# A change to a kernel

A Trainium2 kernel in raw Bass. Each change is traced through the code before it is run; then its result is given, and at the end why.

## The inputs

From the reference program:

~~~python
D_MODEL = 1024
BATCH = 1
SEQ = 2048
DEPTH = 1
MLA_HEADS = 8
MLA_Q_RANK = 256
MLA_KV_RANK = 128
MLA_NOPE_DIM = 64
MLA_ROPE_DIM = 32
MLA_QK_DIM = MLA_NOPE_DIM + MLA_ROPE_DIM
MLA_V_DIM = 64
MLA_WIDTH = MLA_HEADS * MLA_V_DIM
DSA_HEADS = 8
DSA_KV_HEADS = 2
DSA_HEAD_DIM = 64
DSA_WIDTH = DSA_HEADS * DSA_HEAD_DIM
DSA_ROT_DIM = DSA_HEAD_DIM // 4
IDX_HEADS = 8
IDX_DIM = 32
IDX_ROT_DIM = IDX_DIM // 4
INDEX_TOPK_MAX = 256
ROPE_THETA = 500000.0
Q_BLOCK = 128
NORM_EPS = 1e-6
IN_SPLITS = (
    MLA_Q_RANK, MLA_KV_RANK, MLA_ROPE_DIM, MLA_WIDTH,
    DSA_HEADS * DSA_HEAD_DIM, DSA_KV_HEADS * DSA_HEAD_DIM,
    DSA_KV_HEADS * DSA_HEAD_DIM, DSA_WIDTH,
    IDX_HEADS * IDX_DIM, IDX_DIM, IDX_HEADS,
    D_MODEL, D_MODEL,
)
D_IN = sum(IN_SPLITS)
N_MIXERS = 4
EPS = 1e-6
NEG = -1e30
BIG = 1e30
T5_BUCKETS = 32
T5_MAX_DIST = 128
ATTN_HEADS = 16
HEAD_DIM = D_MODEL // ATTN_HEADS
KV_HEADS = 4
GQA = ATTN_HEADS // KV_HEADS
SWA_WINDOW = 128
RWKV_HEAD = 64
def setup_inputs(seed=0):
    out = dict(first_inputs(seed))
    for name, value in second_inputs(seed + 1).items():
        if name != "x":
            out[name + "_2"] = value
    return out
def setup_inputs(seed=0):
    import zlib
    import numpy as np
    out = dict(_drawn_inputs(seed))
    spreads = {}
    factors = {'norm_gain': 8.0,
     'b_merge': 8.0,
     'mla_q_norm': 8.0,
     'mla_kv_norm': 8.0,
     'mla_q_gain': 8.0,
     'mla_k_gain': 8.0,
     'dsa_q_gain': 8.0,
     'dsa_k_gain': 8.0,
     'norm_g_2': 5.798,
     'a_sinks_2': 64.0}
    for name, (base, spread) in spreads.items():
        noise = np.random.default_rng([zlib.crc32(name.encode()), seed]).standard_normal(out[name].shape)
        drawn = base * np.exp(spread * noise) if base else spread * noise
        out[name] = __import__('jax').numpy.asarray(drawn.astype(out[name].dtype))
    for name, factor in factors.items():
        out[name] = (out[name] * factor).astype(out[name].dtype)
    return out
~~~

## The kernel

This version passes the check below. Parts that the changes do not touch are left out, as marked.

~~~python
import math
from contextlib import ExitStack
import numpy as np
import concourse.bass as bass
from concourse import mybir
from concourse.alu_op_type import AluOpType as ALU
F32 = mybir.dt.float32
F32R = mybir.dt.float32r
BF16 = mybir.dt.bfloat16
I32 = mybir.dt.int32
ACT = mybir.ActivationFunctionType
AX = mybir.AxisListType
P = 128
T = 2048
# ... lines 15 to 20 left out
H = 8
QK, NOPE, ROPE_M = 96, 64, 32
HD = 64
KV = 2
IDX = 32
# ... lines 26 to 32 left out
WH, WKV, WG = 16, 4, 4
# ... lines 34 to 51 left out
    def __call__(self, name, shape, dtype=F32):
# ... lines 53 to 91 left out
def stage_front(nc, sem, ident, a, h_dram, qkT, qbT, kbT, qiT, kiT, va, vb, wi, bias, mla):
# ... lines 93 to 96 left out
    S = 4
    stores_of = lambda z: 96 if BLOCKS[z % 6] == 5 else 32
    stored_until = lambda z: sum(stores_of(y) for y in range(z % S, z, S))
    with ExitStack() as c:
        sb = lambda n, s, d=F32: c.enter_context(nc.sbuf_tensor(f"b_{n}", s, d))
# ... lines 102 to 110 left out
        cc = sb("cc", [P, 416])
        pm = sb("pm", [P, 2, M_W])
        ch = sb("ch", [P, 3, P], F32R)
# ... lines 114 to 147 left out
        bias.start(sem, c, p_u[0:WH, 2, 0:3 * P])
# ... lines 149 to 159 left out
        t_stored = sem("b_t_stored", S)
# ... lines 161 to 173 left out
        def rotate(ops, eng, x, table, t, tmp, done):
# ... lines 175 to 181 left out
            eng.drain()
            ops.tensor_tensor(x, tmp[:, 0, 0:n, 0:rd], tmp[:, 1, 0:n, 0:rd], ALU.add).then_inc(done, 1)
        @block.sync
        def _(sp):
# ... lines 186 to 230 left out
            for n in range(n_slots + 1):
                i, s = divmod(n, 12)
                if n == 12 * NT + 1:
                    sp.wait_ge(projected, 3 * NT)
                    for z in range(6 * 4 - S, 6 * 4):
                        sp.wait_ge(t_stored[z % S], stored_until(z) + stores_of(z))
# ... lines 237 to 247 left out
            for z in range(6 * NT - S, 6 * NT):
                sp.wait_ge(t_stored[z % S], stored_until(z) + stores_of(z))
            sp.wait_ge(v_stored, 32 * NT)
        @block.scalar
        def _(act):
# ... lines 253 to 261 left out
            def evacuate(t, x):
# ... lines 263 to 265 left out
                if x == 0:
# ... lines 267 to 273 left out
                    nc.scalar.activation(wi_all[:, t], p[:, 416 + IDX:416 + IDX + H], ACT.Copy,
                                         scale=H ** -0.5 * IDX ** -0.5).then_inc(wi_made, 1)
# ... lines 276 to 294 left out
            def turn(use):
# ... lines 296 to 299 left out
                if kind == "X":
# ... lines 301 to 303 left out
                    for x in range(4):
                        k = 4 * j + x
                        last = nc.scalar.activation(xh[:, t % 2, k], src[:, x * P:(x + 1) * P], ACT.Copy,
                                                    scale=gain[:, k:k + 1])
# ... lines 308 to 313 left out
                else:
                    z = place(t, j)
                    if z >= S:
                        act.wait_ge(t_stored[z % S], stored_until(z))
# ... lines 318 to 320 left out
            def read_up(t, u):
# ... lines 322 to 327 left out
                if u < 2:
                    nc.scalar.activation(qk[:, t % 2, 4 * QK * u:4 * QK * (u + 1)], p[:, 0:4 * QK], ACT.Copy,
                                         scale=rs1[:, t, 0:1]).then_inc(q_up, 1)
# ... lines 331 to 333 left out
                nc.scalar.activation(heads(t)[:, H + 4 * b:H + 4 * b + 4, 0:NOPE], kv[:, :, 0:NOPE],
                                     ACT.Copy, scale=rs1[:, t, 1:2]).then_inc(q_up, 1)
                if t >= 1 and b == 0:
                    act.wait_ge(v_stored, 32 * t)
                nc.scalar.activation(vv[:, 4 * b:4 * b + 4, 0], kv[:, :, NOPE:], ACT.Copy,
                                     scale=rs1[:, t, 1:2]).then_inc(v_hi, 1)
# ... lines 340 to 366 left out
            def round_up():
                act.wait_ge(const_in, 16 * 5)
                for n in range(n_w, n_raw):
# ... lines 370 to 372 left out
                    nc.scalar.activation(dst, src, ACT.Copy, scale=c_gain[:, k:k + 1]).then_inc(w_hi, 1)
# ... lines 374 to 400 left out
        def _(dve):
            def mean_x(t):
                dve.wait_ge(squared, t + 1)
                nc.vector.tensor_scalar(ms[:, t:t + 1], ss[:, t:t + 1], 1.0 / D, EPS, ALU.mult,
                                        ALU.add).then_inc(meaned, 1)
            def norm_x(t):
                dve.wait_ge(rooted, t + 1)
                nc.vector.reciprocal(rs[:, t:t + 1], sd[:, t:t + 1])
                dve.drain()
                nc.vector.tensor_scalar(xt[:, t % 2], xt[:, t % 2], rs[:, t:t + 1], None, ALU.mult)\
                    .then_inc(x_normed, 1)
            def turn(use):
# ... lines 413 to 423 left out
                elif kind == "C":
                    dve.wait_ge(c_hi, t + 1)
                    nc.vector.tensor_tensor(cl[:], src[:, 0:3 * P].rearrange("p (k t) -> p k t", t=P),
                                            ch[:].bitcast(F32), ALU.subtract).then_inc(done, 1)
# ... lines 428 to 456 left out
            def means(t):
# ... lines 458 to 463 left out
                dve.drain()
# ... lines 465 to 467 left out
                nc.vector.tensor_scalar(ms2[:, 16:26], st2[:, 16:26], 1.0 / HD, EPS, ALU.mult,
                                        ALU.add).then_inc(meaned2, 1)
            def norms(t):
                dve.wait_ge(rooted2, t + 1)
                nc.vector.reciprocal(rs2[:], sd2[:])
                dve.drain()
# ... lines 474 to 532 left out
        def _(pool):
            g = nc.gpsimd
            def angle_tables():
# ... lines 536 to 538 left out
                pool.drain()
                g.tensor_tensor(ang, pos[:].unsqueeze(2).broadcast_to([P, NT, NF]),
                                freq[:].unsqueeze(1).broadcast_to([P, NT, NF]), ALU.mult)
                pool.drain()
                for which, quarter in ((0, 0.25), (1, 0.0)):
                    g.tensor_scalar(turns, ang, 1 / TWO_PI, quarter, ALU.mult, ALU.add)
                    pool.drain()
                    g.tensor_scalar(turns, turns, ROUNDER, None, ALU.add)
                    pool.drain()
                    g.tensor_scalar(turns, turns, ROUNDER, None, ALU.subtract)
                    pool.drain()
                    part = cos2[:].rearrange("p t f -> p (t f)")[:, 0:NT * NF].rearrange("p (t f) -> p t f", f=NF)
                    src = ang
                    for value in (PI_A, PI_B, PI_C):
                        g.tensor_scalar(part, turns, -value, None, ALU.mult)
                        pool.drain()
                        g.tensor_tensor(red[:, which], part, src, ALU.add)
                        pool.drain()
                        src = red[:, which]
                    if quarter:
                        g.tensor_scalar(red[:, which], red[:, which], math.pi / 2, None, ALU.add)
                        pool.drain()
# ... lines 561 to 585 left out
            def rotate_index(t):
# ... lines 587 to 591 left out
                pool.drain()
            def gains(t):
# ... lines 594 to 603 left out
                pool.drain()
                rotate(g, pool, head_b(t)[:, :, 0:ROT_D], 1, t, rot_p, roped_p)
                pool.drain()
            pool.dma_start(pos_i[:], a["positions_p"]).then_inc(pos_in, 16)
            g.memset(ident[:], 0.0)
            pool.drain()
# ... lines 610 to 627 left out
        def _(pe):
# ... lines 629 to 651 left out
            def project(t, x, part):
                use, w = 3 * t + x, PARTS[x][1]
                if part == 0:
# ... lines 655 to 657 left out
                    if use >= 2:
# ... lines 659 to 661 left out
                        elif read % 3 == 1:
# ... lines 663 to 672 left out
            def up_project(t, u):
# ... lines 674 to 676 left out
                if t == 0:
                    pe.wait_ge(w_lo, 3 * KD + (2 if u < 2 else 3))
                    if u == 2:
                        bias.wait_read(pe)
# ... lines 681 to 686 left out
                if u < 2:
                    s = slice(4 * QK * u, 4 * QK * (u + 1))
                    for k in range(2):
                        last = mm3(nc.tensor, p_u[:, use % 3, 0:4 * QK], (ch[:, k], cl[:, k]),
                                   (uqs[0][:, k, s], uqs[1][:, k, s]), start=k == 0, stop=k == 1)
                else:
                    s = slice(GT * (u - 2), GT * (u - 1))
                    last = mm3(nc.tensor, p_u[:, use % 3], (ch[:, 2], cl[:, 2]), (ukvs[0][:, s], ukvs[1][:, s]),
# ... lines 695 to 697 left out
            turn(("X", 0, 0))
            turn(("X", 0, 1))
            for n in range(n_slots):
# ... lines 701 to 703 left out
                if n == 9:
                    bias.tensor(pe)
# ... lines 706 to 709 left out
class Attention:
# ... lines 711 to 717 left out
    packed = True
    batched = False
# ... lines 720 to 724 left out
    def pool_unit(self, pool, n): ...
    def wait_bias(self, dve, n, s): ...
    def act_sub(self, act, n, s, shift): ...
    def shift_made(self, dve, n, shift): ...
# ... lines 729 to 733 left out
    def least_max(self, n, s):
        return -3e38
def schedule(units, behind, lead, output_late, batched):
    steps, late = [], []
    blocks = 0
    for n in range(len(units) + behind):
        m = n - behind
        s_steps = []
        if n < len(units):
            for s in range(4):
                keys = units[n]["keys"][s]
                for c, k0 in enumerate(range(0, keys, GT)):
                    s_steps.append(("S", n, s, c, k0, min(GT, keys - k0), k0 + GT >= keys))
        b_steps = [("B", m, i, j, s0) for i, (j, s0) in enumerate(units[m]["blocks"])] + [("V", m)] if m >= 0 else []
        pending = []
        def take_scores():
            nonlocal pending
            step = s_steps.pop(0)
            steps.append(step)
            steps.extend(pending)
            pending = []
            if step[6] and not batched:
                pending = [("E", n, step[2])]
            elif step[6] and step[2] == 3:
                pending = [("E", n, s) for s in range(4)]
        for _ in range(min(lead, len(s_steps))):
            take_scores()
        total, rest = len(b_steps), len(s_steps)
        for x in range(total):
            steps.append(b_steps[x])
            blocks += steps[-1][0] == "B"
            while late and late[0][1] <= blocks:
                steps.append(("O", late.pop(0)[0]))
            while s_steps and (rest - len(s_steps)) * total < (x + 1) * rest:
                take_scores()
        while s_steps:
            take_scores()
        steps += pending
        if m >= 0:
            late.append((m, blocks + output_late))
    return steps + [("O", n) for n, _ in late]
def stage_attention(nc, sem, tag, ident, layer, space):
    units = layer.units
    R, S = layer.depth, layer.split_ring
    steps = schedule(units, R - 1, layer.lead, layer.output_late,
                     layer.batched)
    n_b = [sum(len(u["blocks"]) for u in units[:n]) for n in range(len(units) + 1)]
    A = layer.score_banks
    B = 6 - A
    ring = lambda n, place: (n_b[n] + n + place) % B
    n_sub = lambda n, s: 4 * n + s
    with ExitStack() as c:
        sb = lambda n, s, d=F32: space(f"{tag}_{n}", s, d)
        probs = [layer.place_probs(space, r) for r in range(R)]
# ... lines 788 to 793 stand in the diff
        inv = sb("inv", [P, 2, 4])
        spread = sb("spread", [P, 2, GT])
        halves = sb("halves", [P, 2, GT])
        lower = sb("lower", [HD, GT])
        ot = sb("ot", [HD, 2, GT])
        p_s = c.enter_context(nc.psum_tensor(f"{tag}_p_s", [P, A, GT], F32))
        p_t = c.enter_context(nc.psum_tensor(f"{tag}_p_t", [P, B, GT], F32))
        p_o = c.enter_context(nc.psum_tensor(f"{tag}_p_o", [P, 2, GT], F32))
        scored, moved, shifted, exped, turned, hi_done, lo_done, multiplied, inverted, inv_turned, spread_done, weighed, out_done = (
            sem(f"{tag}_{n}") for n in ("scored", "moved", "shifted", "exped", "turned", "hi_done",
                                        "lo_done", "multiplied", "inverted", "inv_turned", "spread_done",
                                        "weighed", "out_done"))
        stored, lowered = sem(f"{tag}_stored", 2), sem(f"{tag}_lowered")
        n_s = [sum(-(-k // GT) for u in units[:n] for k in u["keys"]) for n in range(len(units) + 1)]
        output_read = weighed if layer.packed else out_done
        layer.setup(nc, sem, space, dict(exped=exped, inverted=inverted, multiplied=multiplied, moved=moved,
                                            lo_done=lo_done, n_b=n_b, n_s=n_s, stored=stored))
        block = c.enter_context(nc.Block())
        @block.sync
        def _(sp):
            ahead = layer.ahead
            for n in range(ahead):
                layer.load(sp, n)
            for n in range(len(units)):
                if n + ahead < len(units):
                    layer.load(sp, n + ahead)
                if n >= 1:
                    sp.wait_ge(out_done, n)
                    sp.dma_start(layer.store(n - 1), ot[:, (n - 1) % 2]).then_inc(stored[(n - 1) % 2], 16)
                layer.sync_unit(sp, n)
            n = len(units) - 1
            sp.wait_ge(out_done, n + 1)
            sp.dma_start(layer.store(n), ot[:, n % 2]).then_inc(stored[n % 2], 16)
            for p in range(2):
                sp.wait_ge(stored[p], 16 * len(range(p, len(units), 2)))
            layer.sync_end(sp)
        @block.tensor
        def _(pe):
            layer.pe_start(pe)
            i = 0
            behind = []
            def multiply():
                n, place, j, s0 = behind.pop(0)
                b = n_b[n] + place
                if place == 0:
                    layer.wait_values(pe, n)
# ... lines 840 to 843 left out
                v, last = layer.values(n, j), place == len(units[n]["blocks"]) - 1
                hi, lo = th[:, b % S, s0 * P:GT], tl[:, b % S, s0 * P:GT]
                if layer.packed:
# ... lines 847 to 855 left out
            def wait_bank(n, place):
# ... lines 857 to 860 left out
                if r - n_b[m] - m == len(units[m]["blocks"]):
# ... lines 862 to 864 left out
            for step in steps:
                if step[0] == "S":
                    _, n, s, ch, k0, w, last = step
                    if s == 0 and ch == 0:
                        layer.wait_scores(pe, n)
                    if i >= A:
                        pe.wait_ge(moved, i - A + 1)
                    layer.scores(p_s[:, i % A, 0:w], n, s, k0, w).then_inc(scored, 1)
                    i += 1
                elif step[0] == "B":
                    _, n, place, j, s0 = step
                    if place == 0:
                        pe.wait_ge(exped, n_sub(n, 3) + 1)
                    wait_bank(n, place)
                    for s in range(s0, 4):
                        last = nc.tensor.transpose(p_t[:, ring(n, place), s * P:(s + 1) * P],
                                                   probs[n % R][:, s, j * P:(j + 1) * P], ident[:])
                    last.then_inc(turned, 1)
                    behind.append((n, place, j, s0))
                    if len(behind) > layer.lag:
                        multiply()
                elif step[0] == "V":
                    n = step[1]
                    place = len(units[n]["blocks"])
                    wait_bank(n, place)
                    pe.wait_ge(inverted, n + 1)
                    for s in range(4):
                        last = nc.tensor.transpose(p_t[:, ring(n, place), s * P:(s + 1) * P],
                                                   inv[:, n % 2, s:s + 1].broadcast_to([P, P]), ident[:])
                    last.then_inc(inv_turned, 1)
            while behind:
                multiply()
        @block.vector
        def _(dve):
            layer.dve_start(dve)
            i = 0
            for step in steps:
                if step[0] == "S":
                    _, n, s, ch, k0, w, last = step
                    if ch == 0:
                        layer.wait_bias(dve, n, s)
                        if n >= R and s == 0:
                            dve.wait_ge(turned, n_b[n - R + 1])
                    dve.wait_ge(scored, i + 1)
                    nc.vector.tensor_tensor_reduce(
                        out=probs[n % R][:, s, k0:k0 + w], in0=p_s[:, i % A, 0:w],
# ... lines 911 to 935 stand in the diff
                    if b >= S:
                        dve.wait_ge(multiplied, b - S + 1)
                    dve.wait_ge(hi_done, b + 1)
                    nc.vector.tensor_tensor(tl[:, b % S, s0 * P:GT], p_t[:, ring(n, place), s0 * P:GT],
                                            th[:, b % S, s0 * P:GT].bitcast(F32),
                                            ALU.subtract).then_inc(lo_done, 1)
                    if place == 0:
                        dve.wait_ge(exped, n_sub(n, 3) + 1)
                        layer.add_sinks(dve, n, sums[:, n % R])
                        if n >= 2:
                            dve.wait_ge(inv_turned, n - 1)
                        nc.vector.reciprocal(inv[:, n % 2], sums[:, n % R]).then_inc(inverted, 1)
                elif step[0] == "O":
                    n = step[1]
                    dve.wait_ge(multiplied, n_b[n + 1])
                    dve.wait_ge(spread_done, n + 1)
                    if not layer.packed:
                        if n >= 2:
                            dve.wait_ge(stored[n % 2], 16 * (n // 2))
                        nc.vector.tensor_tensor(ot[:, n % 2], p_o[0:HD, n % 2], spread[0:HD, n % 2],
                                                ALU.mult).then_inc(out_done, 1)
                        continue
                    if n >= 2:
                        dve.wait_ge(out_done, n - 1)
                    nc.vector.tensor_tensor(halves[:, n % 2], p_o[:, n % 2], spread[:, n % 2],
                                            ALU.mult).then_inc(weighed, 1)
        @block.scalar
        def _(act):
            layer.act_start(act)
            for step in steps:
                if step[0] == "E":
                    _, n, s = step
                    act.wait_ge(shifted, n + 1 if layer.batched else n_sub(n, s) + 1)
                    x = probs[n % R][:, s, 0:units[n]["keys"][s]]
                    layer.act_sub(act, n, s, shift[:, n % R, s:s + 1])
                    if n >= R and s == 0:
                        act.wait_ge(inverted, n - R + 1)
                    nc.scalar.activation(x, x, ACT.Exp, bias=shift[:, n % R, s:s + 1], scale=layer.scale,
                                         accum_out=sums[:, n % R, s:s + 1]).then_inc(exped, 1)
                elif step[0] == "B":
                    _, n, place, j, s0 = step
                    b = n_b[n] + place
                    act.wait_ge(turned, b + 1)
                    if b >= S:
                        act.wait_ge(multiplied, b - S + 1)
                    nc.scalar.activation(th[:, b % S, s0 * P:GT], p_t[:, ring(n, place), s0 * P:GT],
                                         ACT.Copy).then_inc(hi_done, 1)
                elif step[0] == "V":
                    n = step[1]
                    act.wait_ge(inv_turned, n + 1)
                    if n >= 2:
                        act.wait_ge(output_read, n - 1)
                    nc.scalar.activation(spread[:, n % 2], p_t[:, ring(n, len(units[n]["blocks"]))],
                                         ACT.Copy).then_inc(spread_done, 1)
# ... lines 990 to 1007 stand in the diff
    def __init__(self, nc, qkT, va, oT, bias_job, at, lo_odd):
        self.nc, self.qkT, self.va, self.oT, self.bias_job, self.at = nc, qkT, va, oT, bias_job, at
        self.of = [(h, NG - 1 - g if h % 2 else g) for h in range(H) for g in range(NG)]
        self.units = [dict(keys=[P * (NG * g + s + 1) for s in range(4)],
                           blocks=[(j, max(0, j - 4 * g)) for j in range(4 * g + 4)])
                      for _, g in self.of]
        pairs = {("hi", 0): at, ("hi", 1): at + 7 * H_HALF // 4, ("lo", 0): at + H_HALF, ("lo", 1): lo_odd}
        self.q, self.k = ([[nc.alloc_sbuf_tensor_at(f"mla_{x}_{half}{p}", [QK, T], F32R,
                                                    offset=pairs[half, p] + H_HALF // 8 * z) for p in range(2)]
                           for half in ("hi", "lo")] for z, x in enumerate("qk"))
        self.v = nc.alloc_sbuf_tensor_at("mla_v", [P, 2, NT, P], F32R, offset=at + H_HALF // 4)
        self.first_in = [nc.alloc_semaphore(name=f"mla_first_in{g}") for g in range(NG)]
    def place_probs(self, space, r):
        return self.nc.alloc_sbuf_tensor_at(f"mla_probs{r}", [P, 4, T], F32,
                                            offset=self.at + (5 * r + 2) * H_HALF // 4 - r * H_HALF // 2)
    def setup(self, nc, sem, space, sems):
        sb = lambda n, s, d=F32: space(f"mla_{n}", s, d)
        self.sems = sems
        self.none = sb("none", [P, GT])
        self.causal = sb("causal", [P, GT])
        self.in_ = sem("mla_in", 2)
        self.bias_made = sem("mla_bias_made")
        self.bias_job.start_spread(sem)
    def pool_start(self, pool):
# ... lines 1032 to 1034 left out
        pool.drain()
# ... lines 1036 to 1053 left out
    def load_unit(self, sp, n):
# ... lines 1055 to 1059 left out
        elif g == 0:
# ... lines 1061 to 1077 left out
    def scores(self, out, n, s, k0, w):
        p, t = n // NG % 2, self.of[n][1] * 4 + s
        q = [x[p][:, t * P:(t + 1) * P] for x in self.q]
        k = [x[p][:, k0:k0 + w] for x in self.k]
        return mm3(self.nc.tensor, out, q, k, start=True, stop=True)
    def bias(self, n, s, k0, w):
        if k0 + w == self.units[n]["keys"][s]:
            return self.causal[:, GT - w:GT]
        return self.none[:, 0:w]
# ... lines 1087 to 1093 left out
HALVINGS = 10
# ... lines 1095 to 1100 left out
H_HALF = NT * KD * P * 4
# ... lines 1102 to 1105 left out
def index_steps(tiles, chunks):
# ... lines 1107 to 1114 left out
    steps, given = [("W", 0), ("W", 1)], 0
    def give(count):
        nonlocal given
        for _ in range(min(count, total - given)):
            u, k = divmod(given, KD)
            steps.append(("G", u, k))
            given += 1
            chunk, g = order[u]
            if k == KD - 1:
                if (chunk, g) == (0, NG - 1):
                    steps.append(("W", 2))
                elif (chunk, g) == (2, 1):
                    steps.append(("W", 3))
                elif g == 0 and 3 <= chunk < len(gate_chunks()) - 1:
                    steps.append(("W", chunk + 1))
    passed = 0
    for n, t in enumerate(tiles + [None]):
        before, after = tiles[n - 1] if n else None, tiles[n - 2] if n >= 2 else None
# ... lines 1133 to 1144 left out
        for place, _, step in sorted(marks):
# ... lines 1146 to 1154 left out
    steps.append(("R", tiles[-1]))
# ... lines 1156 to 1164 left out
        sb = lambda n, s, d=F32: space(f"i_{n}", s, d)
# ... lines 1166 to 1198 left out
def stage_index(nc, sem, ident, given, space, mask, gates, after):
    with ExitStack() as c:
        sb = lambda n, s, d=F32: space(f"i_{n}", s, d)
# ... lines 1202 to 1209 left out
        bias = sb("bias", [P, T], BF16)
        halves = sb("halves", [P, HALVINGS + 1])
# ... lines 1212 to 1231 left out
        stored, w_hi, w_split, filled, evacuated = (
            sem(f"i_{n}") for n in ("stored", "w_hi", "w_split", "filled", "evacuated"))
        g_stored, q_later = sem("i_g_stored", 2), sem("i_q_later", 2)
        consts, scored, relued, summed, masked, started, signed, stepped, counted, turned, made, fixed = (
# ... lines 1236 to 1238 left out
        def chunks(t):
# ... lines 1240 to 1243 left out
        steps = index_steps(tiles, chunks)
# ... lines 1245 to 1252 left out
        def _(sp):
# ... lines 1254 to 1258 left out
            for u, (n, g) in enumerate(order):
# ... lines 1260 to 1262 left out
                if u == len(order) - 3:
                    sp.wait_ge(filled, u)
                    sp.wait_ge(stored, 32)
# ... lines 1266 to 1275 left out
        def _(pe):
            pe.wait_ge(k_in, 80)
            n = 0
            for step in steps:
                if step[0] == "I":
                    _, t, h, k0, width = step
# ... lines 1282 to 1309 left out
        def _(act):
            act.wait_ge(bias_in, 16)
            n = 0
            for step in steps:
# ... lines 1314 to 1321 left out
                elif step[0] == "H":
# ... lines 1323 to 1328 left out
                    nc.scalar.activation(above[:, 0:keys], score[:, x % 2, 0:keys], ACT.Sign,
                                         bias=less[:, x % 2:x % 2 + 1],
# ... lines 1331 to 1337 left out
                elif step[0] == "G" and step[2] == KD - 1:
# ... lines 1339 to 1345 left out
                    else:
                        nc.scalar.activation(ob[:, u % 2], p_g[:, u % 3], func,
                                             bias=bias_m[:, bias_col:bias_col + 1]).then_inc(evacuated, 1)
        @block.gpsimd
        def _(pool):
            nc.gpsimd.iota(steps8[:], pattern=[[1, 8]], base=0, channel_multiplier=0,
                           allow_small_or_imprecise_dtypes=True).then_inc(consts, 1)
            def fix(t):
                keys = P * (t + 1)
                nth = tiles[-1] + place[t] if t in place else t
                if t in place:
                    pool.wait_ge(made, place[t] + 1)
                else:
                    if t >= 1:
                        pool.wait_ge(stored, 16 * t)
                    nc.gpsimd.memset(bias[:, 0:keys], 0.0)
                    pool.drain()
# ... lines 1363 to 1366 left out
                pool.dma_start(mask[t * P:(t + 1) * P, 0:keys], bias[:, 0:keys]).then_inc(stored, 16)
# ... lines 1368 to 1373 left out
            def halve(t, i):
# ... lines 1375 to 1378 left out
                pool.drain()
                at = less[:, x % 2:x % 2 + 1]
                nc.gpsimd.tensor_scalar(at, side[:], widths[:, x % 2, i:i + 1], at, ALU.mult,
                                        ALU.add).then_inc(stepped, 1)
                pool.drain()
# ... lines 1384 to 1397 left out
            pool.wait_ge(stored, 16 * NT)
        @block.vector
        def _(dve):
# ... lines 1401 to 1405 left out
            for step in steps:
# ... lines 1407 to 1417 left out
                if step[0] == "I":
                    _, _, h, k0, width = step
                    dve.wait_ge(relued, n + 1)
                    r, acc = relu[:, n % 3, 0:width], score[:, x % 2, k0:k0 + width]
                    if h == 0:
                        if x >= 2:
                            dve.wait_ge(made, x - 1)
                        nc.vector.tensor_scalar(acc, r, w[:, t, 0:1], None, ALU.mult).then_inc(summed, 1)
                    else:
                        dve.wait_ge(summed, n + 1 - len(chunks(t)))
                        nc.vector.scalar_tensor_tensor(out=acc, in0=r, scalar=w[:, t, h:h + 1], in1=acc,
                                                       op0=ALU.mult, op1=ALU.add).then_inc(summed, 1)
                    n += 1
                elif step[0] == "M":
# ... lines 1432 to 1435 left out
                    dve.drain()
                    nc.vector.tensor_tensor(rng[:], lim[:, 0:1], lim[:, 1:2], ALU.subtract)
                    dve.drain()
                    nc.vector.tensor_scalar(widths[:, x % 2], halves[:], rng[:], 1.25, ALU.mult, ALU.mult)
                    dve.drain()
                    nc.vector.tensor_tensor(less[:, x % 2:x % 2 + 1], widths[:, x % 2, 0:1], lim[:, 0:1],
                                            ALU.subtract).then_inc(started, 1)
                elif step[0] == "T":
                    above_mid = bias[:, 0:keys]
                    dve.wait_ge(stored, 16 * (tiles[-1] + x))
# ... lines 1446 to 1448 left out
                    dve.drain()
                    nc.vector.tensor_scalar(above_mid, s, mid[:], None, ALU.is_ge, ALU.add,
                                            accum_out=count[:])
                    dve.drain()
                    nc.vector.tensor_scalar(few[:], count[:], TOPK - 0.5, None, ALU.is_lt)
                    dve.drain()
                    nc.vector.tensor_scalar(off[:], few[:], NEG, None, ALU.mult)
                    nc.vector.tensor_tensor(left[:], few[:], count[:], ALU.mult)
                    dve.drain()
# ... lines 1458 to 1463 left out
                    dve.drain()
                    nc.vector.tensor_scalar(rounds[:], rounds[:], 3.5, 0.125, ALU.add, ALU.mult)
                    dve.drain()
                    nc.vector.tensor_scalar(rounds[:], rounds[:], ROUNDER, None, ALU.add)
                    dve.drain()
                    nc.vector.tensor_scalar(rounds[:], rounds[:], ROUNDER, None, ALU.subtract)
                    dve.drain()
                    nc.vector.tensor_copy(rounds_i[:], rounds[:])
                    dve.drain()
                    n_rounds = dve.value_load(rounds_i[0:1, 0:1], min_val=1, max_val=TOPK // 8)
                    whole = score[:, x % 2, 0:keys + 8]
                    with dve.Fori(0, n_rounds) as _i:
# ... lines 1476 to 1478 left out
                        dve.drain()
# ... lines 1480 to 1482 left out
                        dve.drain()
                        nc.vector.tensor_tensor(best[:], best[:], gone[:], ALU.add)
                        dve.drain()
                        nc.vector.match_replace(out=whole, in_to_replace=best[:], in_values=whole, imm_value=NEG)
                        dve.drain()
                    nc.vector.tensor_scalar(bias[:, 0:keys], s, NEG / 2, NEG, ALU.is_ge,
                                            ALU.mult).then_inc(made, 1)
class Dsa(Attention):
    scale = HD ** -0.5
    tag = "dsa"
    def __init__(self, nc, qbT, kbT, vb, mask, oT, early, late):
# ... lines 1494 to 1499 left out
        self.q_in, self.m_in, self.kv_in = ([nc.alloc_semaphore(name=f"dsa_{n}{x}") for x in range(count)]
                                            for n, count in (("q_in", 2), ("m_in", 2), ("kv_in", 2)))
        self.units = [dict(keys=[P * (t + 1)] * 4, blocks=[(j, 0) for j in range(t + 1)])
                      for t in range(NT) for g in range(KV)]
# ... lines 1504 to 1521 left out
    def load(self, sp, n):
# ... lines 1523 to 1525 left out
        sp.wait_ge(self.sems["moved"], self.sems["n_s"][KV * (t - 1)])
# ... lines 1527 to 1540 left out
    def sync_unit(self, sp, n):
        if n == 4 * KV:
            for p in range(2):
                sp.wait_ge(self.sems["stored"][p], 16 * KV)
# ... lines 1545 to 1552 left out
    def bias(self, n, s, k0, w):
        return self.m[:, n // KV % 2, k0:k0 + w]
# ... lines 1555 to 1570 left out
class BiasJob:
# ... lines 1572 to 1576 left out
        sb = lambda n, s: ctx.enter_context(self.nc.sbuf_tensor(f"t_{n}", s, F32))
# ... lines 1578 to 1595 left out
    def start_spread(self, sem):
        self.stored = sem("t_stored")
    def store(self, sp, piece):
        n = P // self.pieces
        sp.dma_start(self.spread[:, piece * n:(piece + 1) * n],
                     self.row[:].unsqueeze(1).broadcast_to([WH, n, 3 * P])).then_inc(self.stored, 16)
    def finish(self, sp):
        sp.wait_ge(self.stored, 16 * self.pieces)
# ... lines 1604 to 1644 left out
def stage_banded(nc, sem, ident, x1, rs, band, spread, hT, oT, at, final):
# ... lines 1646 to 1652 left out
    with ExitStack() as c:
        space = Space(nc, (at + 6 * BAND_W + 8192, nc.sbuf_usable_end))
        sb = lambda n, s, d=F32: space(f"win_{n}", s, d)
# ... lines 1656 to 1659 left out
        b = sb("bias", [P, WH, 2 * P])
# ... lines 1661 to 1669 left out
        ot = sb("ot", [P, 2, GT])
        lower = sb("lower", [P, GT])
        sink8 = sb("sink8", [P, WH])
        maxes, shift, sink_arg, e_sink, sums, total = (
            sb(n, [P, 3, 4]) for n in ("maxes", "shift", "sink_arg", "e_sink", "sums", "total"))
# ... lines 1675 to 1680 left out
        x_stored, stored = (sem(f"win_{n}", 2) for n in ("x_stored", "stored"))
# ... lines 1682 to 1702 left out
        def _(sp):
# ... lines 1704 to 1710 left out
            for m in range(2 * WKV + UNITS):
# ... lines 1712 to 1715 left out
                if u >= 0:
                    t, g = divmod(u, WKV)
                    sp.wait_ge(out_done, u + 1)
                    sp.dma_start(oT[g * 4 * HD:(g + 1) * 4 * HD, t * P:(t + 1) * P].rearrange("(h d) t -> d h t", d=HD),
                                 ot[0:HD, u % 2].rearrange("p (h t) -> p h t", t=P)).then_inc(stored[u % 2], 16)
# ... lines 1721 to 1726 left out
                if u == 58:
                    sp.wait_ge(projected, CHUNKS * NT)
                    for p in range(2):
                        sp.wait_ge(x_stored[p], 32 * NT // 2)
                        sp.wait_ge(stored[p], 64)
# ... lines 1732 to 1734 left out
            for p in range(2):
                sp.wait_ge(stored[p], 16 * UNITS // 2)
        @block.gpsimd
        def _(pool):
# ... lines 1739 to 1751 left out
            def sink_argument(u):
                h = 4 * (u % WKV)
                pool.wait_ge(shifted, u + 1)
                if u >= 3:
                    pool.wait_ge(exped, 4 * (u - 3) + 4)
                nc.gpsimd.tensor_tensor(sink_arg[:, u % 3], sink[:, h:h + 4], shift[:, u % 3], ALU.add)\
                    .then_inc(sink_shifted, 1)
            def add_sinks(u):
                pool.wait_ge(exped, 4 * u + 4)
# ... lines 1761 to 1787 left out
        def _(pe):
# ... lines 1789 to 1820 left out
            def score(u):
# ... lines 1822 to 1826 left out
                for half in range(2):
                    if u >= 1:
                        pe.wait_ge(moved, 4 * (u - 1) + 2 * half + 2)
# ... lines 1830 to 1843 left out
            def values(u):
# ... lines 1845 to 1847 left out
                if u >= 1:
                    pe.wait_ge(out_done, u)
# ... lines 1850 to 1872 left out
        def _(act):
# ... lines 1874 to 1924 left out
            def exponentials(u, half):
                act.wait_ge(shifted, u + 1)
# ... lines 1927 to 1931 left out
                for x in (2 * half, 2 * half + 1):
                    y = probs[:, u % 3, x, first_key(u):]
                    nc.scalar.activation(y, y, ACT.Exp, bias=shift[:, u % 3, x:x + 1], scale=BAND_SCALE,
                                         accum_out=sums[:, u % 3, x:x + 1]).then_inc(exped, 1)
            def lower_half(u):
                act.wait_ge(multiplied, u + 1)
                if u >= 1:
                    act.wait_ge(out_done, u)
                nc.scalar.activation(lower[0:HD], p_o[HD:P], ACT.Copy).then_inc(lowered, 1)
# ... lines 1941 to 1943 left out
            def round_z(k):
# ... lines 1945 to 1947 left out
                nc.scalar.activation(final.zh[:, k], final.x[:, k % 2], ACT.Copy,
                                     scale=gain[:, k:k + 1]).then_inc(z_hi, 1)
            for k in range(KD):
                act.wait_ge(w_in_done[k // 2], 16)
                nc.scalar.activation(wh[late][:, k], raw_of(k), ACT.Copy, scale=gain[:, k:k + 1]).then_inc(w_hi, 1)
# ... lines 1953 to 1968 left out
        def _(dve):
            def evacuate(t, ch):
# ... lines 1971 to 1975 left out
                else:
                    dve.wait_ge(q_hi, 2 * t + ch)
# ... lines 1978 to 2005 left out
            def largest(u):
                g, k0 = u % WKV, first_key(u)
# ... lines 2008 to 2011 left out
                for x in range(4):
                    dve.wait_ge(scored, 2 * u + x // 2 + 1)
                    nc.vector.tensor_tensor_reduce(
                        out=probs[:, u % 3, x, k0:], in0=p_s[:, x // 2, x % 2, k0:], in1=b[:, 4 * g + x, k0:],
                        scale=1.0, scalar=sink8[:, 4 * g + x:4 * g + x + 1], op0=ALU.add, op1=ALU.max,
                        accum_out=maxes[:, u % 3, x:x + 1]).then_inc(moved, 1)
                if u >= 3:
                    dve.wait_ge(exped, 4 * (u - 3) + 4)
                    dve.wait_ge(sink_shifted, u - 2)
                dve.wait_ge(moved, 4 * u + 4)
                nc.vector.tensor_scalar(shift[:, u % 3], maxes[:, u % 3], -BAND_SCALE, None,
                                        ALU.mult).then_inc(shifted, 1)
# ... lines 2024 to 2028 left out
            def join(u):
                dve.wait_ge(lowered, u + 1)
                if u >= 2:
                    dve.wait_ge(stored[u % 2], 16 * (u // 2))
                nc.vector.tensor_tensor(ot[0:HD, u % 2], p_o[0:HD], lower[0:HD], ALU.add).then_inc(out_done, 1)
# ... lines 2034 to 2037 left out
            dve.drain()
# ... lines 2039 to 2067 left out
class BandInputs:
    def __init__(self, nc, ctx, at, x1, gain, sinks, w_qkv):
        self.x1, self.gain_dram, self.sinks, self.w_qkv = x1, gain, sinks, w_qkv
        self.gain = ctx.enter_context(nc.sbuf_tensor("win_gain", [P, KD], F32))
# ... lines 2072 to 2077 left out
        self.x_in = [nc.alloc_semaphore(name=f"win_x_in{x}") for x in range(2)]
# ... lines 2079 to 2107 left out
def stage_merge(nc, sem, given, gates, w_out, residual, out, rs, at, band):
# ... lines 2109 to 2111 left out
    with ExitStack() as c:
# ... lines 2113 to 2116 left out
        sb = lambda n, s, d=F32: space(f"m_{n}", s, d)
# ... lines 2118 to 2132 left out
        m_in, x_in, stored = (sem(f"m_{n}", 2) for n in ("m_in", "x_in", "stored"))
        (w_hi, w_lo, gated, o_hi, o_lo, branched, weighed, summed, a_hi, a_lo, filled, added, squared, meaned,
         rooted) = (
            sem(f"m_{n}") for n in ("w_hi", "w_lo", "gated", "o_hi", "o_lo", "branched", "weighed", "summed", "a_hi",
# ... lines 2137 to 2148 left out
        def _(sp):
# ... lines 2150 to 2168 left out
            def load_x(t):
                if t >= 2:
                    sp.wait_ge(stored[t % 2], 16 * (t // 2))
                    sp.wait_ge(squared, t - 1)
                sp.dma_start(x[:, t % 2], residual[rows(t), :]).then_inc(x_in[t % 2], 16)
            def store(t):
                sp.wait_ge(added, t + 1)
                sp.dma_start(out[rows(t), :], x[:, t % 2]).then_inc(stored[t % 2], 16)
# ... lines 2177 to 2213 left out
            for p in range(2):
                sp.wait_ge(stored[p], 16 * (NT // 2))
        @block.tensor
        def _(pe):
            def branch(g):
                for f in range(KD):
                    if g == 0:
                        pe.wait_ge(w_lo, f + 1)
                    if KD * g + f >= 4:
                        pe.wait_ge(weighed, KD * g + f - 3)
# ... lines 2224 to 2251 left out
        def _(act):
# ... lines 2253 to 2277 left out
            def round_band(ch):
# ... lines 2279 to 2281 left out
                for k in range(KD):
                    n = KD * ch + k
                    act.wait_ge(band_in[n // 2], 16)
                    nc.scalar.activation(band.wh[ch][:, k], band_part(n), ACT.Copy,
                                         scale=band.gain[:, k:k + 1]).then_inc(band_hi, 1)
# ... lines 2287 to 2312 left out
        def _(dve):
# ... lines 2314 to 2321 left out
            def weigh(g, f):
# ... lines 2323 to 2326 left out
                nc.vector.tensor_tensor(y, p_b[:, f % 4], y, ALU.mult).then_inc(weighed, 1)
                dve.wait_ge(weighed, n + 1)
                if g >= 1:
                    dve.wait_ge(a_lo, 4 * (g - 1) + f // 2 + 1)
                nc.vector.tensor_tensor(merged[:, f], y[:, 0], y[:, 1], ALU.add).then_inc(summed, 1)
# ... lines 2332 to 2337 left out
            def add(t):
                dve.wait_ge(x_in[t % 2], 16 * (t // 2 + 1))
                dve.wait_ge(filled, t + 1)
                nc.vector.tensor_tensor(x[:, t % 2], p_y[:, t % 2].rearrange("p a b -> p (a b)"), x[:, t % 2],
                                        ALU.add).then_inc(added, 1)
            def mean(t):
                dve.wait_ge(squared, t + 1)
                nc.vector.tensor_scalar(ms[:, t:t + 1], ss[:, t:t + 1], 1.0 / D, EPS, ALU.mult,
                                        ALU.add).then_inc(meaned, 1)
# ... lines 2347 to 2385 left out
def stage_final(nc, sem, given, x1, w_out, final_gain, out, at):
# ... lines 2387 to 2389 left out
    with ExitStack() as c:
        space = Space(nc, (at + 6 * BAND_W + 16384, nc.sbuf_usable_end))
        sb = lambda n, s, d=F32: space(f"f_{n}", s, d)
# ... lines 2393 to 2404 left out
        r_in, stored = (sem(f"f_{n}", 2) for n in ("r_in", "stored"))
# ... lines 2406 to 2414 left out
        def _(sp):
# ... lines 2416 to 2423 left out
            def load_r(t):
                if t >= 2:
                    sp.wait_ge(stored[t % 2], 16 * (t // 2))
# ... lines 2427 to 2526 left out
        def _(dve):
# ... lines 2528 to 2532 left out
            def add(t):
# ... lines 2534 to 2560 left out
def program(nc, a, out):
    with ExitStack() as c:
# ... lines 2563 to 2576 left out
        with ExitStack() as c1:
            bias = BiasJob(nc, c1, a["one_hot"], a["t5_table_2"], spread)
# ... lines 2579 to 2611 left out
def front_layouts(given):
    by_part = lambda x, n: np.ascontiguousarray(x.reshape(n, P).T)
    w = given["w_in"][0]
    packed = np.zeros((3, KD, P, GT), w.dtype)
    for part, (columns, _) in enumerate(PARTS):
        for c0, n, at in columns:
            packed[part, :, :, at:at + n] = w[:, c0:c0 + n].reshape(KD, P, n)
    packed = packed.reshape(3 * KD // 2, 2, P, GT).transpose(0, 2, 1, 3).reshape(3 * KD // 2, P, 2 * GT)
# ... lines 2620 to 2648 left out
~~~

## The check

Each version is built for the chip and then run in the instruction-level simulator with its race detector on. The run must end, and the outputs must be finite and agree with the reference within bounds. A version can fail by a data race, a semaphore race, a deadlock, NaN or inf, wrong values, a read of memory that it has not written, or a refusal by the build. The simulator fills memory that was never written with NaN and refuses most reads of bytes that still belong to an earlier tile.

## Change 1, to the kernel above

~~~diff
--- before.py
+++ after.py
@@ -788,6 +788,7 @@
         maxes = sb("maxes", [P, R, 4, 4])
         top = sb("top", [P, R, 4])
         shift = sb("shift", [P, R, 4])
+        pairs = sb("pairs", [P, 3])
         th = sb("th", [P, S, GT], F32R)
         tl = sb("tl", [P, S, GT], F32R)
         sums = sb("sums", [P, R, 4])
@@ -911,25 +912,6 @@
                         in1=layer.bias(n, s, k0, w), scale=1.0, scalar=layer.least_max(n, s),
                         op0=ALU.add, op1=ALU.max, accum_out=maxes[:, n % R, s, ch:ch + 1]).then_inc(moved, 1)
                     i += 1
-                    if layer.batched:
-                        if s == 3:
-                            if n >= R:
-                                dve.wait_ge(exped, n_sub(n - R, 3) + 1)
-                            dve.wait_ge(moved, i)
-                            nc.vector.tensor_scalar(shift[:, n % R], maxes[:, n % R, :, 0], -layer.scale, None,
-                                                    ALU.mult).then_inc(shifted, 1)
-                            layer.shift_made(dve, n, shift[:, n % R])
-                    elif last:
-                        m = maxes[:, n % R, s, 0:1]
-                        dve.wait_ge(moved, i)
-                        if ch > 0:
-                            m = top[:, n % R, s:s + 1]
-                            nc.vector.tensor_reduce(m, maxes[:, n % R, s, 0:ch + 1], AX.X, ALU.max)
-                            dve.drain()
-                        if n >= R:
-                            dve.wait_ge(exped, n_sub(n - R, s) + 1)
-                        nc.vector.tensor_scalar(shift[:, n % R, s:s + 1], m, -layer.scale, None,
-                                                ALU.mult).then_inc(shifted, 1)
                 elif step[0] == "B":
                     _, n, place, j, s0 = step
                     b = n_b[n] + place
@@ -990,18 +972,39 @@
         @block.gpsimd
         def _(pool):
             layer.pool_start(pool)
-            for n in range(len(units)):
-                layer.pool_unit(pool, n)
-                if layer.packed:
-                    pool.wait_ge(weighed, n + 1)
-                    if n >= 1:
-                        pool.wait_ge(out_done, n)
-                    nc.gpsimd.tensor_copy(lower[:], halves[HD:P, n % 2]).then_inc(lowered, 1)
-                    pool.wait_ge(lowered, n + 1)
-                    if n >= 2:
-                        pool.wait_ge(stored[n % 2], 16 * (n // 2))
-                    nc.gpsimd.tensor_tensor(ot[:, n % 2], halves[0:HD, n % 2], lower[:],
-                                            ALU.add).then_inc(out_done, 1)
+            i = 0
+            def shift_of(n, s, chunks):
+                m = maxes[:, n % R, s, 0:chunks]
+                while chunks > 1:
+                    chunks = (chunks + 1) // 2
+                    least = m.shape[-1] - chunks
+                    y = pairs[:, 2:3] if chunks == 1 else pairs[:, 0:2]
+                    nc.gpsimd.tensor_tensor(y, m[:, 0:chunks], m[:, least:least + chunks], ALU.max)
+                    pool.drain()
+                    m = y
+                if n >= R:
+                    pool.wait_ge(exped, n_sub(n - R, s) + 1)
+                nc.gpsimd.tensor_scalar(shift[:, n % R, s:s + 1], m, -layer.scale, None, ALU.mult).then_inc(shifted, 1)
+            for step in steps:
+                if step[0] == "S":
+                    _, n, s, ch, k0, w, last = step
+                    i += 1
+                    if last:
+                        pool.wait_ge(moved, i)
+                        shift_of(n, s, ch + 1)
+                elif step[0] == "O":
+                    n = step[1]
+                    layer.pool_unit(pool, n)
+                    if layer.packed:
+                        pool.wait_ge(weighed, n + 1)
+                        if n >= 1:
+                            pool.wait_ge(out_done, n)
+                        nc.gpsimd.tensor_copy(lower[:], halves[HD:P, n % 2]).then_inc(lowered, 1)
+                        pool.wait_ge(lowered, n + 1)
+                        if n >= 2:
+                            pool.wait_ge(stored[n % 2], 16 * (n // 2))
+                        nc.gpsimd.tensor_tensor(ot[:, n % 2], halves[0:HD, n % 2], lower[:],
+                                                ALU.add).then_inc(out_done, 1)
 class Mla(Attention):
     scale = QK ** -0.5
     tag = "mla"
~~~

### Trace

1. The hunks in order.
 - Hunk 1 adds SBUF scratch `pairs`, [P, 3], one copy with no index for unit or row.
 - Hunk 2 removes from the vector queue the batched branch, the `tensor_reduce` into `top`, the `exped` wait and the `tensor_scalar` into `shift` that increments `shifted`.
 - Hunk 3 makes the gpsimd queue walk `steps`. On the last chunk of each row it waits on `moved`, folds `maxes` through `pairs`, waits on `exped` and writes `shift`. On "O" it runs `pool_unit` and the `lower`/`ot` code.

2. Fold arithmetic. GT is 512 by the layout (four P columns per GT).
 - For four chunks: `chunks` becomes 2, `least` = 4-2 = 2, so m[0:2] is compared with m[2:4] into `pairs[:, 0:2]`. Then `chunks` becomes 1, `least` = 2-1 = 1, and columns 0 and 1 go into `pairs[:, 2:3]`.
 - For three: `least` = 1, m[0:2] against m[1:3]; column 1 is covered twice, which is harmless for a max. Then 1 again.
 - For two: straight to `pairs[:, 2:3]` with `least` = 1.
 - For one: no fold, and `tensor_scalar` reads `maxes` directly.
 The values are the same maximum as before. Outputs never overlap inputs inside one instruction.

3. Operand legality. `maxes`, `pairs` and `shift` are SBUF, so the Trainium skill's PSUM rule for GpSimd (PSUM page) is not touched. Partition start is 0 everywhere, and dtypes are F32. `pairs` is 12 bytes per partition, so no space sum is needed. Every byte of `pairs` is written by a fold before `m = y` is read.

4. `maxes` read after write across engines. Each `tensor_tensor_reduce` increments `moved` once, and the gpsimd `i` counts each "S" step. MLA unit 0 has keys 128 to 512, one chunk per row, so waits are 1, 2, 3, 4. Unit 1 has keys 640 to 1024, two chunks per row, so waits are 6, 8, 10, 12. Last unit: the counter still equals the number of "S" steps. Closed by `pool.wait_ge(moved, i)`.

5. `maxes` write after read. Does the vector engine overwrite slot n % R before gpsimd has read unit n-R? Before its first write it has `dve.wait_ge(turned, n_b[n - R + 1])`. PE reaches those transposes after `exped` >= n_sub(n-R, 3)+1; the scalar engine does each exponential after `shifted` >= n_sub+1; `shifted` comes from the instruction that follows the drained folds. The chain holds.

6. `shift` write after read. The scalar engine reads slot n-R in the exponential, and `pool.wait_ge(exped, n_sub(n - R, s) + 1)` moved along with the write. The reader waits on `shifted`, now raised only by gpsimd, in order. Count per unit is four, matching n_sub. This closes.

7. Batched branch gone. `Attention` prints `batched = False`, and the printed class attributes of `Mla` and `Dsa` set only `scale` and `tag`. The scalar wait is then `n_sub(n, s) + 1`, as gpsimd supplies. Nothing reads `top` in the printed lines any more.

8. Deadlock. Gpsimd at "O" n waits for `weighed` n+1, which the vector queue produces at the same place in `steps`. Among the vector queue's waits, `scored`, `turned`, `hi_done`, `spread_done` and `out_done` n-1 need only earlier steps or the same step on another queue. At "S" gpsimd needs `moved` i, from the same step on the vector queue, and `exped` of unit n-R, earlier. The `stored` wait needs `out_done` of unit n-2, also earlier. The compute queues all follow one list, so no cycle appears among them. `pool_unit` is a stub in the base class; any override is left out.

9. `pairs` inside one call: fold, `pool.drain()`, next fold, `pool.drain()`, then `tensor_scalar`. The reads after writes are covered.

10. `pairs` between calls. MLA unit 1, row 0 (i = 6): fold into `pairs[:, 2:3]`, drain, then `tensor_scalar(shift..., m, ...)` reads `pairs[:, 2:3]` and increments `shifted` to 5. No drain follows. Row 1 (i = 8): the queue does `pool.wait_ge(moved, 8)`, then at once `tensor_tensor(pairs[:, 2:3], ...)`. Is the old read complete? It would need a wait on `shifted`, or `moved` 8 to depend on it. The vector engine's moves 7 and 8 wait on `scored`; PE's score matmuls wait on `moved` i-A+1. `layer.wait_bias` is a hook whose overrides are left out. Nothing printed makes either depend on `shifted` 5. The write after read is therefore unordered by any semaphore or drain.

11. Which rows meet it? For three or four chunks, the first fold goes to `pairs[:, 0:2]`, whose last reader was drained, and its drain then also completes the old `tensor_scalar` before `pairs[:, 2:3]` is written. One-chunk rows do not touch `pairs`. Only rows of exactly two chunks write `pairs[:, 2:3]` first. MLA units with g = 1 have four such rows in succession, and DSA tiles t = 4 to 7 have all four rows at 640 to 1024 keys. The hazard is repeated and does not depend on a rare schedule.

12. Does one queue order it? The Trainium skill's GPSIMD page says each core starts instruction N+1 once its own share of N is done, and that completion does not hold back the next Pool instruction. Both instructions here use the same partitions per core, so the bytes would probably survive on the chip. The check, however, needs an ordering. The kernel itself orders such same-engine reuse: `lower` is rewritten only after `pool.wait_ge(out_done, n)`, whose sole use is gpsimd's own earlier read of `lower`, and in the index stage `dve.wait_ge(made, x - 1)` precedes the vector engine's rewrite of a score slot it read itself. The new code has no counterpart for `pairs`.

13. `lower` and `ot` keep their waits on `out_done`, `lowered` and `stored`, so the accesses to their own bytes stay ordered. `halves[n % 2]` is rewritten after `out_done` n-1, also unchanged.

14. Weighing: arithmetic, counts and cross-engine chains hold. The one fault is `pairs[:, 2:3]`, read by the `shift` instruction of one two-chunk row and overwritten by the next row's fold, first in MLA unit 1 between rows 0 and 1. The forecast is a data race report there; the remaining doubt is whether the detector treats a same-queue write after read on Pool as ordered.

Verdict before the run: it fails with a data race (chance of passing: 22 in 100).

### Result

The version was refused by the build.

~~~text
AssertionError: tensor_tensor on nc.gpsimd: max with in0 dt.float32, in1 dt.float32 and out dt.float32 has no Pool-engine datapath: with a floating-point out the Pool engine runs only pow, or add, subtract and mult on floating-point inputs (neuron-cc: NCC_IBIR766 "the Pool engine only supports pow/add/subtract/mult for float TensorTensor", or NCC_IXCG966 / NCC_IXCG083 when in0 is a 32- or 64-bit integer); use nc.vector.tensor_tensor
  line 2591, in program: stage_attention(nc, sem, "mla", ident, mla, Space(nc, (kept + H_HALF // 4, end)))
  line 972, in stage_attention: @block.gpsimd
  line 994, in _: shift_of(n, s, ch + 1)
  line 982, in shift_of: nc.gpsimd.tensor_tensor(y, m[:, 0:chunks], m[:, least:least + chunks], ALU.max)
~~~

## Why change 1 failed

Another version passed the same check. Against the failing version:

~~~diff
--- before.py
+++ after.py
@@ -786,9 +786,7 @@
         sb = lambda n, s, d=F32: space(f"{tag}_{n}", s, d)
         probs = [layer.place_probs(space, r) for r in range(R)]
         maxes = sb("maxes", [P, R, 4, 4])
-        top = sb("top", [P, R, 4])
         shift = sb("shift", [P, R, 4])
-        pairs = sb("pairs", [P, 3])
         th = sb("th", [P, S, GT], F32R)
         tl = sb("tl", [P, S, GT], F32R)
         sums = sb("sums", [P, R, 4])
@@ -906,10 +904,14 @@
                         layer.wait_bias(dve, n, s)
                         if n >= R and s == 0:
                             dve.wait_ge(turned, n_b[n - R + 1])
+                    least = layer.least_max(n, s)
+                    if ch > 0:
+                        least = maxes[:, n % R, s, ch - 1:ch]
+                        dve.wait_ge(moved, i)
                     dve.wait_ge(scored, i + 1)
                     nc.vector.tensor_tensor_reduce(
                         out=probs[n % R][:, s, k0:k0 + w], in0=p_s[:, i % A, 0:w],
-                        in1=layer.bias(n, s, k0, w), scale=1.0, scalar=layer.least_max(n, s),
+                        in1=layer.bias(n, s, k0, w), scale=1.0, scalar=least,
                         op0=ALU.add, op1=ALU.max, accum_out=maxes[:, n % R, s, ch:ch + 1]).then_inc(moved, 1)
                     i += 1
                 elif step[0] == "B":
@@ -972,31 +974,27 @@
         @block.gpsimd
         def _(pool):
             layer.pool_start(pool)
-            i = 0
-            def shift_of(n, s, chunks):
-                m = maxes[:, n % R, s, 0:chunks]
-                while chunks > 1:
-                    chunks = (chunks + 1) // 2
-                    least = m.shape[-1] - chunks
-                    y = pairs[:, 2:3] if chunks == 1 else pairs[:, 0:2]
-                    nc.gpsimd.tensor_tensor(y, m[:, 0:chunks], m[:, least:least + chunks], ALU.max)
-                    pool.drain()
-                    m = y
-                if n >= R:
-                    pool.wait_ge(exped, n_sub(n - R, s) + 1)
-                nc.gpsimd.tensor_scalar(shift[:, n % R, s:s + 1], m, -layer.scale, None, ALU.mult).then_inc(shifted, 1)
+            i, made, joined = 0, 0, 0
             for step in steps:
                 if step[0] == "S":
                     _, n, s, ch, k0, w, last = step
                     i += 1
                     if last:
                         pool.wait_ge(moved, i)
-                        shift_of(n, s, ch + 1)
+                        if n >= R:
+                            pool.wait_ge(exped, n_sub(n - R, s) + 1)
+                        if joined:
+                            pool.wait_ge(out_done, joined)
+                        made += 1
+                        nc.gpsimd.tensor_scalar(shift[:, n % R, s:s + 1], maxes[:, n % R, s, ch:ch + 1],
+                                                -layer.scale, None, ALU.mult).then_inc(shifted, 1)
                 elif step[0] == "O":
                     n = step[1]
                     layer.pool_unit(pool, n)
                     if layer.packed:
                         pool.wait_ge(weighed, n + 1)
+                        pool.wait_ge(shifted, made)
+                        joined = n + 1
                         if n >= 1:
                             pool.wait_ge(out_done, n)
                         nc.gpsimd.tensor_copy(lower[:], halves[HD:P, n % 2]).then_inc(lowered, 1)
~~~

The message names the instruction: `nc.gpsimd.tensor_tensor(y, m[:, 0:chunks], m[:, least:least + chunks], ALU.max)` in `shift_of`. `maxes` and `pairs` are made by `sb` with its default `F32`, so both inputs and the output are float32.

The deciding rule comes from the message. With a floating-point output, a Pool `tensor_tensor` runs only pow, or add, subtract and mult on floating-point inputs. Max is not among them, and the assertion is raised while the gpsimd block is traced. MLA unit 0 has one chunk per row, so the `while chunks > 1` loop is skipped. Unit 1 begins at 640 keys, two chunks, and is the first unit whose rows enter it. The GPSIMD page states no such limit.

The repair cures this. `shift_of` and `pairs` are gone. The maximum is chained on the vector queue: `least = maxes[:, n % R, s, ch - 1:ch]` seeds the next chunk's `tensor_tensor_reduce` through `scalar=least`, ordered by `dve.wait_ge(moved, i)`. The last chunk's entry then holds the row's maximum. Gpsimd keeps one `tensor_scalar` with `ALU.mult`.

On a chip. The build refuses this version, so no program exists and nothing reaches a chip.

The trace in hindsight. Step 3, "Operand legality", went wrong. It checked memory, partition start and dtype, then closed without testing the operation `ALU.max` for `nc.gpsimd.tensor_tensor`. Step 2 had treated the max folds as executable arithmetic. The printed code gave a warning, though not the rule: the float Pool `tensor_tensor` calls shown with their operation, among them those in `angle_tables`, `sink_argument` and the `ot` sum, use `ALU.mult` or `ALU.add`. The GPSIMD page's selection table lists max only as slower there than on VectorE, which does not establish that the build accepts it.

Steps 10 to 12 recount correctly. Rows 0 and 1 of MLA unit 1 wait for `moved` 6 and 8, and no printed wait or drain separates the `shift` read of `pairs[:, 2:3]` from the next fold's write. Whether the detector would report it is not run, since the build stops first. The passing version has no `pairs`, so it lacks that fault. Step 14 called it "the one fault", which was false.

To carry over. When work moves from the vector engine to gpsimd, check each instruction's ALU operation together with its dtypes, as well as memory and partitions: by the message, a float `tensor_tensor` with max is refused on Pool.
